# A change to a kernel

A Trainium2 kernel in raw Bass. Each change is traced through the code before it is run; then its result is given, and at the end why.

## The inputs

From the reference program:

~~~python
D_MODEL = 1024
BATCH = 1
SEQ = 512
DEPTH = 1
MIX_WIDTH = D_MODEL
MOBA_WIDTH = MIX_WIDTH // 2
MOBA_HEAD_DIM = 64
MOBA_HEADS = MOBA_WIDTH // MOBA_HEAD_DIM
MOBA_BLOCK = 256
MOBA_TOPK = 3
QUERY_CHUNK = 128
GDN_WIDTH = MIX_WIDTH - MOBA_WIDTH
GDN_HEAD_DIM = 128
GDN_HEADS = GDN_WIDTH // GDN_HEAD_DIM
GDN_CONV = 4
GDN_CHUNK = 64
IN_SPLITS = (MOBA_WIDTH,) * 4 + (GDN_WIDTH,) * 4 + (GDN_HEADS, GDN_HEADS)
IN_WIDTH = sum(IN_SPLITS)
RMS_EPS = 1e-6
NEG_INF = -1e30
A_HEADS = 4
A_DK = 128
A_DV = 128
A_CHUNK = 64
A_QK_W = A_HEADS * A_DK
A_V_W = A_HEADS * A_DV
B_HEADS = 8
B_KV_GROUPS = 2
B_HPG = B_HEADS // B_KV_GROUPS
B_HEAD_DIM = 64
B_Q_W = B_HEADS * B_HEAD_DIM
B_KV_W = B_KV_GROUPS * B_HEAD_DIM
CMP_LEN = 32
CMP_STRIDE = 16
CMP_HIDDEN = 256
SEL_LEN = 64
SEL_TOPK = 16
WINDOW = 512
Q_BLOCK = 128
FORCE_SCORE = 1e4
NEG = -1e30
ROPE_THETA = 500000.0
ROT_DIM = B_HEAD_DIM // 4
D_FF = 4 * D_MODEL
EPS = 1e-6
N_IN = int(sum(IN_SIZES))
def setup_inputs(seed=0):
    out = dict(first_inputs(seed))
    for name, value in second_inputs(seed + 1).items():
        if name != "x":
            out[name + "_2"] = value
    return out
def setup_inputs(seed=0):
    import zlib
    import numpy as np
    out = dict(_drawn_inputs(seed))
    spreads = {}
    factors = {'norm1_g_2': 5.4,
     'lb_param_2': 2.814,
     'hgrn_norm_g_2': 8.0,
     'cmp_pe_k_2': 8.0,
     'cmp_pe_v_2': 38.128,
     'cmp_w1_k_2': 2.87,
     'cmp_w2_k_2': 2.875,
     'norm2_g_2': 14.184,
     'final_g_2': 7.791}
    for name, (base, spread) in spreads.items():
        noise = np.random.default_rng([zlib.crc32(name.encode()), seed]).standard_normal(out[name].shape)
        drawn = base * np.exp(spread * noise) if base else spread * noise
        out[name] = __import__('jax').numpy.asarray(drawn.astype(out[name].dtype))
    for name, factor in factors.items():
        out[name] = (out[name] * factor).astype(out[name].dtype)
    return out
~~~

## The kernel

This version passes the check below. Parts that the changes do not touch are left out, as marked.

~~~python
from contextlib import ExitStack
import numpy as np
import concourse.bass as bass
from concourse import mybir
F32 = mybir.dt.float32
F32R = mybir.dt.float32r
I32 = mybir.dt.int32
ALU = mybir.AluOpType
ACT = mybir.ActivationFunctionType
AX = mybir.AxisListType.X
P = 128
T = 512
NT = T // P
D = 1024
KD = D // P
NC = 512
EPS = 1e-6
# ... lines 18 to 25 left out
UPS = 4
D1_SLABS = 3
Q1_SLABS = 4
O1_SLABS = 2
# ... lines 30 to 32 left out
BR_UNITS = 8
# ... lines 34 to 36 left out
U_DZ = U_D1 + UPS * D1_SLABS
U_Q1 = U_DZ + UPS
U_O1 = U_Q1 + UPS * Q1_SLABS
U_B2 = U_O1 + UPS * O1_SLABS
U_AI = U_B2 + UPS * B2_SLABS
U_Q2 = U_AI + UPS
U_GATE = U_Q2 + UPS * Q2_SLABS
U_BR = U_GATE + UPS * GATE_SLABS
U_O2 = U_BR + BR_UNITS
U_FF = U_O2 + UPS * O2_SLABS
SLAB_D1 = 1
SLAB_DZ = SLAB_D1 + D1_SLABS
SLAB_Q1 = SLAB_DZ + 1
SLAB_O1 = SLAB_Q1 + Q1_SLABS
SLAB_B2 = SLAB_O1 + O1_SLABS
SLAB_AI = SLAB_B2 + B2_SLABS
SLAB_Q2 = SLAB_AI + 1
SLAB_GATE = SLAB_Q2 + Q2_SLABS
# ... lines 55 to 58 left out
U_HALF = UPS * FF1_SLABS + 2 * FF2_UNITS
N_UNITS = U_FF + FF_HALVES * U_HALF
SLAB_END = SLAB_FF + FF_HALVES * SLABS_HALF
RING = 4
# ... lines 63 to 113 left out
def two_blocks(nc, units, consts, params, x, w_ba, norm_post, final_g, positions, pe_kv, w1_kv, w2_kv, out):
# ... lines 115 to 119 left out
    with ctx:
# ... lines 121 to 125 left out
        SMALL = sb("small", [P, 384], F32, 14.5)
# ... lines 127 to 129 left out
        X = sb("residual", [P, NT, D], F32, 48)
        ht_hi = sb("ht_hi", [P, KD, T], F32R, 64)
        ht_lo = sb("ht_lo", [P, KD, T], F32R, 80)
        def const(name):
            a, b = CONST_COLS[name]
            return C[:, a:b]
        def param(name, k=0, n=1):
            a = PARAM_COLS[name][0] + k
            return PAR[:, a:a + n]
        ident = const("ident")
# ... lines 140 to 142 left out
        xn = sb("normalized", [P, NT, D], F32, 160)
# ... lines 144 to 148 left out
        diag = sb("rstd_diagonal", [P, T], F32, 204)
# ... lines 150 to 163 left out
        mixed = sb("mixed", [P, NT, D], F32, 96)
        post_w = sb("norm_post_sb", [P, D], F32, 196)
        acc = [nc.alloc_psum_tensor(f"acc{b}", [P, NC], F32) for b in range(4)]
        aux = [nc.alloc_psum_tensor(f"aux{b}", [P, NC], F32) for b in range(4)]
        consts_in, ident_in, params_in = sem("consts_in"), sem("ident_in"), sem("params_in")
        diag_ready, row_summed, row_ready = sem("diag_ready"), sem("row_summed"), sem("row_ready")
# ... lines 170 to 172 left out
        raw_in = [sem(f"raw_in{j}") for j in range(RING)]
# ... lines 174 to 177 left out
        acc_out = [sem(f"acc_out{b}") for b in range(4)]
        dve = sem("dve_step")
        flipped = sem("flipped")
        flip_hi = sem("flip_hi")
        flip_lo = sem("flip_lo")
# ... lines 183 to 199 left out
        def alone(eng):
            eng.sem_inc(wait_passed, 1)
# ... lines 202 to 206 left out
        def weight_piece(pe, unit, j, b, k0, hi, lo, slab, first, last, tokens_out):
# ... lines 208 to 210 left out
            if first:
                pe.wait_ge(acc_out[b], slab)
            for kk in range(2):
                k = k0 + kk
                cols = slice(b * P, (b + 1) * P)
# ... lines 216 to 233 left out
        def slab_in_pieces(pe, unit, hi, lo, slab, tokens_out, units=UPS):
            at = [0]
            def fill(n):
                for p in range(at[0], min(at[0] + n, 4 * units)):
                    j, b = divmod(p, 4)
                    weight_piece(pe, unit + j, j, b, 2 * j, hi, lo, slab, j == 0, j == units - 1, tokens_out)
                at[0] += n
            return fill
        def wait_bank(eng, b, slab, last_unit):
            if b < 3:
                eng.wait_ge(acc_ready[b], slab + 1)
            else:
                eng.wait_ge(unit_used, last_unit + 1)
        def flip_chunk(pe, source, k, n):
            if n >= 4:
                pe.wait_ge(flip_lo, n - 3)
                pe.wait_ge(flip_hi, n - 3)
            for t in range(NT):
                done = nc.tensor.transpose(aux[k % 4][:, t * P:(t + 1) * P], source(t, k), ident)
            done.then_inc(flipped, 1)
# ... lines 254 to 256 left out
        def residual_chunk(t, k):
            return X[:, t, k * P:(k + 1) * P]
        def weight_unit(pe, unit, j, hi, lo, slab, tokens_out, count):
            pe.wait_ge(flip_lo, count + 2 * j + 2)
            for b in range(4):
                weight_piece(pe, unit + j, j, b, 2 * j, hi, lo, slab, j == 0, j == UPS - 1, tokens_out)
        def opening_slab(pe, unit, slab, tokens_out, count, chunk_ready, rows):
            for k in range(4):
                chunk_ready(k)
                flip_chunk(pe, residual_chunk, k, count + k)
            pe.wait_ge(flip_lo, count + 2)
            fill = slab_in_pieces(pe, unit, ht_hi, ht_lo, slab, tokens_out)
            for k in range(4, KD):
                fill(1)
                chunk_ready(k)
                flip_chunk(pe, residual_chunk, k, count + k)
            weight_unit(pe, unit, 1, ht_hi, ht_lo, slab, tokens_out, count)
            weight_unit(pe, unit, 2, ht_hi, ht_lo, slab, tokens_out, count)
            pe.wait_ge(flip_lo, count + KD)
            pe.wait_ge(consts_in, 16)
            pe.wait_ge(diag_ready, rows + 1)
            nc.tensor.matmul(aux[0][:], const("ones"), diag[:], start=True, stop=True).then_inc(row_summed, 1)
            weight_unit(pe, unit, 3, ht_hi, ht_lo, slab, tokens_out, count)
        def flip_hi_part(act, hi, chunks, count, weight, first=0):
            for k in range(first, chunks):
                act.wait_ge(flipped, count + k + 1)
                nc.scalar.activation(hi[:, k], aux[k % 4][:], ACT.Copy, scale=weight(k)).then_inc(flip_hi, 1)
        def flip_lo_chunk(eng, hi, lo, k, count, weight):
            eng.wait_ge(flip_hi, count + k + 1)
            nc.vector.scalar_tensor_tensor(out=lo[:, k], in0=aux[k % 4][:], scalar=weight(k),
                                           in1=hi[:, k].bitcast(F32), op0=ALU.mult,
                                           op1=ALU.subtract).then_inc(flip_lo, 1)
        def flip_lo_part(eng, hi, lo, chunks, count, weight):
            for k in range(chunks):
                flip_lo_chunk(eng, hi, lo, k, count, weight)
        FLIP1, FLIP_MIXED = 0, KD
        FLIP2 = FLIP_MIXED + KD
        FLIP_A, FLIP_B = FLIP2 + KD, FLIP2 + KD + 4
        FLIP3 = FLIP_B + 4
        def rsqrt(step, v, y, t):
            step(nc.vector.tensor_scalar(y.bitcast(I32), v.bitcast(I32), -0.5, float(0x5f3759df),
# ... lines 298 to 304 left out
        def rstd_diagonal(step):
            for t in range(NT):
                done = nc.vector.tensor_scalar(diag[:, t * P:(t + 1) * P], ident, rstd[:, t:t + 1], None, ALU.mult)
                if t < NT - 1:
                    step(done)
            done.then_inc(diag_ready, 1)
        def rstd_row(eng, rows):
            eng.wait_ge(row_summed, rows + 1)
            nc.vector.tensor_copy(R[:], aux[0][:]).then_inc(row_ready, 1)
            eng.wait_ge(row_ready, rows + 1)
        def small(a, n):
            return SMALL[:, a:a + n]
        ff_scale = small(348, 4)
        ss, rstd, tmp4 = small(0, 4), small(4, 4), small(8, 4)
# ... lines 319 to 325 stand in the diff
        scored = sem("scored")
        biased = sem("biased")
        probs = sem("probs_ready")
        probs_flipped = sem("probs_flipped")
        probs_out = sem("probs_out")
# ... lines 331 to 339 left out
        def attention_on_tensor(pe, first, steps, B, score, values, fill):
            def scores(n):
# ... lines 342 to 349 left out
                score(n, B.scores[n % B.ring][:, :w], slice(t * P, (t + 1) * P), w).then_inc(scored, 1)
            def flip(n):
# ... lines 352 to 354 left out
                for j in range(n % NT + 1):
                    done = nc.tensor.transpose(B.flips[n % len(B.flips)][:, j * P:(j + 1) * P],
                                               B.pr[:, n % B.ring, j * P:(j + 1) * P], ident)
# ... lines 358 to 377 left out
        def attention_on_scalar(act, first, steps, B, beside):
# ... lines 379 to 383 left out
            for n in range(steps + B.lag):
                if n < steps:
# ... lines 386 to 389 left out
                    nc.scalar.activation(B.pr[:, n % B.ring, :w], B.pr[:, n % B.ring, :w], ACT.Exp,
                                         scale=-1.0, bias=nmin[:, m:m + 1],
# ... lines 392 to 395 left out
        def attention_on_vector(eng, first, steps, B, step, stage, parts, opened, bias, gate, result, beside):
# ... lines 397 to 402 left out
            def negate(n):
# ... lines 404 to 408 left out
                nc.vector.tensor_tensor_reduce(
                    out=B.pr[:, n % B.ring, :w], in0=B.scores[n % B.ring][:, :w], in1=bias(n)[:, T - w:],
                    scale=1.0, scalar=3.0e38, op0=ALU.add, op1=ALU.min,
# ... lines 412 to 442 left out
        on = {n: sem(n) for n in names}
# ... lines 444 to 460 left out
        HB = {n: sb(f"hgrn_{n}", [P, T], F32, 160 + 2 * i) for i, n in enumerate(hn)}
# ... lines 462 to 493 left out
        fin_w = sb("final_sb", [P, D], F32, 192)
        sq4 = sb("half_squares", [P, NC], F32, 196)
        last_y = [small(352 + t, 1) for t in range(NT)]
# ... lines 497 to 521 left out
        def hgrn_head_on_tensor(pe, h, fill):
            KD, KT, QL, KL = (HB[f"{n}{h % 2}"] for n in ("KD", "KT", "QL", "KL"))
# ... lines 524 to 529 left out
            for t in range(NT):
                done = nc.tensor.transpose(aux[0][:, t * P:(t + 1) * P], KL[:, t * P:(t + 1) * P], ident)
# ... lines 532 to 534 left out
            for t in range(NT):
                a, m, z = t * P, t * P + CHUNKS, (t + 1) * P
                qd = PB2[:, h]
                nc.tensor.matmul(aux[1][0:CHUNKS, a:m], KD[:, a:m], qd[:, a:m], start=True, stop=True)
                nc.tensor.matmul(aux[1][0:CHUNKS, m:z], KT[:, a:m], qd[:, m:z], start=True, stop=True)
                done = nc.tensor.matmul(aux[1][CHUNKS:P, m:z], KD[:, m:z], qd[:, m:z], start=True, stop=True)
            done.then_inc(on["h_attn"], 1)
            fill(3)
# ... lines 543 to 549 left out
            fill(3)
# ... lines 551 to 558 left out
                    done = nc.tensor.matmul(o, QL[:, t * P:(t + 1) * P], HB["SS"][:, (t - 1) * P:t * P],
                                            start=False, stop=True)
            done.then_inc(on["h_o"], 1)
            if h >= 2:
                for k in range(3):
# ... lines 564 to 571 stand in the diff
                pe.wait_ge(acc_out[b], SLAB_Q2)
            for h in range(HG):
                hgrn_head_on_tensor(pe, h, slab_in_pieces(pe, h * UPS + U_Q2, ht_hi, ht_lo, h + SLAB_Q2, h >= 2))
            fill = slab_in_pieces(pe, U_GATE, ht_hi, ht_lo, SLAB_GATE, False)
            fill(1)
            pe.wait_ge(on["rot_used"], N_ROPED)
            rotate(pe, aux[0], ROPED[-1])
            fill(10)
            for kv in range(2):
# ... lines 581 to 593 left out
                if kv == 0:
                    fill(4)
# ... lines 596 to 598 left out
                    fill(1)
                    pe.wait_ge(flip_lo, FLIP_A + 2)
            pe.wait_ge(flip_lo, FLIP_A + 4)
# ... lines 602 to 661 left out
            fill = slab_in_pieces(pe, U_O2 + UPS, mt_hi, mt_lo, SLAB_O2 + 1, True)
            fill(6)
            for k in range(4):
                for t in range(NT):
                    if k == 0:
                        pe.wait_ge(acc_out[t], SLAB_O2 + 1)
# ... lines 668 to 670 left out
            for k in range(4, KD):
                for t in range(NT):
                    if k == 4:
                        pe.wait_ge(acc_out[t], SLAB_O2 + 2)
# ... lines 675 to 679 left out
            for f in range(FF_HALVES):
# ... lines 681 to 683 left out
                with pe.Fori(0, FF_HALVES - f) as n:
                    weight_slab(pe, n * FF2_UNITS + (f * U_HALF + U_FF + UPS * FF1_SLABS), ff_hi, ff_lo,
                                n + (f * SLABS_HALF + SLAB_FF + FF1_SLABS), True, units=FF2_UNITS,
                                operand=(on["fflo_s"], f * 16 + 1))
            slab, unit, paired = SLAB_END - 1, N_UNITS - FF2_UNITS, FF2_UNITS - 2
# ... lines 689 to 694 left out
        def hgrn_exps_on_scalar(act, h):
# ... lines 696 to 701 left out
            nc.scalar.activation(HB[f"KD{h % 2}"][:], HB["B"][:], ACT.Exp, scale=-1.0).then_inc(on["h_exps"], 1)
# ... lines 703 to 713 left out
            nc.scalar.activation(HB["SQ"][:], aux[3][:], ACT.Square).then_inc(on["h_oa"], 1)
        def act_second(act):
            act.dma_start(pos[:], positions).then_inc(pos_in, 16)
            flip_hi_part(act, ht_hi, 4, FLIP2, lambda k: param("norm1", k))
            act.wait_ge(on["post_done"], 12)
# ... lines 719 to 725 stand in the diff
                act.wait_ge(acc_out[b], SLAB_AI)
            nc.scalar.activation(PB2[:, 4:8], PB2[:, 4:8], ACT.Tanh, scale=0.5).then_inc(on["h_th"], 1)
            act.wait_ge(on["h_th"], 1)
            act.wait_ge(on["lb_done"], 1)
            for h in range(HG):
                nc.scalar.activation(LF[:, h], PB2[:, 4 + h], ACT.Ln, scale=c1[:, h:h + 1],
                                     bias=c2[:, h:h + 1]).then_inc(on["h_lf"], 1)
            hgrn_exps_on_scalar(act, 0)
            hgrn_exps_on_scalar(act, 1)
            for b in range(4):
                wait_bank(act, b, SLAB_AI, U_AI + UPS - 1)
                nc.scalar.activation(VH[:, b], acc[b][:], ACT.Copy, scale=rstd[:, b:b + 1]).then_inc(acc_out[b], 1)
# ... lines 738 to 744 left out
            for h in range(HG):
# ... lines 746 to 748 left out
                for b in range(4):
                    wait_bank(act, b, h + SLAB_Q2, h * UPS + (U_Q2 + UPS - 1))
                    if h >= 2:
                        nc.scalar.activation(PA2[:, h - 1, b], acc[b][:], ACT.Copy,
                                             scale=rstd[:, b:b + 1]).then_inc(acc_out[b], 1)
                    else:
                        nc.scalar.activation(PB2[:, h * 4 + (8 + b)], acc[b][:], ACT.Copy).then_inc(acc_out[b], 1)
# ... lines 756 to 760 left out
            for b in range(4):
                act.wait_ge(acc_out[b], SLAB_GATE)
# ... lines 763 to 801 left out
            def gates_tanh(n, gate, at):
                for b in range(4):
                    act.wait_ge(acc_out[b], SLAB_GATE + n + 1)
                nc.scalar.activation(gate[:, at:at + 4], gate[:, at:at + 4], ACT.Tanh,
                                     scale=0.5).then_inc(on["gate_tanh"], 1)
# ... lines 807 to 812 left out
            flip_hi_part(act, yb_hi, 4, FLIP_B, lambda k: 1.0)
            with act.Fori(0, 2) as s:
                for b in range(4):
                    act.wait_ge(on["m_merged"], s * 4 + (b + 1))
                    nc.scalar.activation(mt_hi[:, s * 4 + b], gate_b[:, s * 4 + b], ACT.Copy, scale=0.5)\
                        .then_inc(on["mt_hi_s"], 1)
            flip_hi_part(act, ht_hi, KD, FLIP3, lambda k: param("norm2", k))
            for t in range(NT):
                act.wait_ge(acc_out[t], SLAB_FF)
                nc.scalar.activation(xn[:, t], X[:, t], ACT.Square,
                                     accum_out=ss[:, t:t + 1]).then_inc(on["x3_squares"], 1)
            with act.Fori(0, FF_HALVES) as f:
                with act.Fori(0, FF1_SLABS) as i:
                    for b in range(4):
                        act.wait_ge(on["fflo_s"], f * 16 + i * 4 + 1)
                        wait_bank(act, b, f * SLABS_HALF + i + SLAB_FF, f * U_HALF + i * UPS + (U_FF + UPS - 1))
                        nc.scalar.activation(ff_r[:, b], acc[b][:], ACT.Relu).then_inc(acc_out[b], 1)
                    for b in range(4):
# ... lines 831 to 848 stand in the diff
            V = nc.vector
            def mean_root(squares):
                eng.wait_ge(squares, NT)
                step(V.tensor_scalar(ss, ss, 1.0 / D, EPS, ALU.mult, ALU.add))
                rsqrt(step, ss, rstd, tmp4)
            def rotary_tables():
# ... lines 855 to 857 left out
                step(V.tensor_scalar(ang, turns, const("inv_freq"), None, ALU.mult))
                for s, quarter in ((0, 0.25), (1, 0.0)):
                    red = rope[:, s]
                    step(V.tensor_scalar(turns, ang, float(1 / (2 * np.pi)), quarter, ALU.mult, ALU.add))
# ... lines 862 to 864 left out
                    for part in TWO_PI_PARTS[1:]:
                        step(V.scalar_tensor_tensor(out=red, in0=turns, scalar=-float(part), in1=red,
                                                    op0=ALU.mult, op1=ALU.add))
                    if s == 0:
                        step(V.tensor_scalar(red, red, float(np.pi / 2), None, ALU.add))
                    done = V.tensor_scalar(red, red, 3.1415925, -3.1415925, ALU.min, ALU.max)
# ... lines 871 to 882 stand in the diff
                    wait_bank(eng, b, i + SLAB_B2, i * UPS + (U_B2 + UPS - 1))
                    V.tensor_tensor(PB2[:, i * 4 + b], acc[b][:], R[:], ALU.mult).then_inc(acc_out[b], 1)
            feature_slab_out(0)
            V.tensor_tensor(c1, param("lb", 0, 4), param("lb", 4, 4), ALU.subtract).then_inc(on["lb_in"], 1)
            eng.wait_ge(on["lb_tanh"], 1)
# ... lines 888 to 893 left out
            for b in range(4):
                eng.wait_ge(acc_out[b], SLAB_AI)
# ... lines 896 to 907 left out
            def hgrn_gates_on_vector(h):
                B, E, KD, KT, QL, KL = HB["B"], HB["E"], *(HB[f"{n}{h % 2}"] for n in ("KD", "KT", "QL", "KL"))
# ... lines 910 to 940 left out
            def hgrn_head_on_vector(h):
# ... lines 942 to 962 left out
                V.tensor_reduce(heads(h_ss)[:, :, one], HB["SQ"][:].rearrange("p (t d) -> p t d", t=NT),
                                AX, ALU.add).then_inc(on["h_summed"], 1)
            hgrn_gates_on_vector(0)
            hgrn_gates_on_vector(1)
            for h in range(HG):
# ... lines 968 to 974 left out
                if h == 2:
                    for b in range(4):
                        eng.wait_ge(acc_out[b], SLAB_Q2 + 2)
# ... lines 978 to 1012 left out
            def scale_gate(n, b, gate, at):
                wait_bank(eng, b, SLAB_GATE + n, U_GATE + UPS * n + UPS - 1)
                V.tensor_tensor(gate[:, at + b], acc[b][:], R[:], ALU.mult).then_inc(acc_out[b], 1)
# ... lines 1016 to 1076 left out
            def branch_a_out(s, b):
# ... lines 1078 to 1081 left out
                V.scalar_tensor_tensor(out=chunk, in0=chunk, scalar=1.0, in1=acc[b][:], op0=ALU.add,
                                       op1=ALU.mult).then_inc(acc_out[b], 1)
# ... lines 1084 to 1109 left out
            with eng.Fori(0, 2) as s:
                for b in range(4):
                    both = gate_b[:, s * 4 + b]
                    wait_bank(eng, b, s + (SLAB_BR + 2), s * 2 + (U_BR + 5))
                    V.scalar_tensor_tensor(out=TM[:, b % 2], in0=both, scalar=1.0, in1=acc[b][:], op0=ALU.add,
                                           op1=ALU.mult).then_inc(acc_out[b], 1)
                    eng.wait_ge(acc_out[b], s + (SLAB_BR + 3))
# ... lines 1117 to 1120 left out
            def add_to_residual(slab, last_unit, n, scale=None):
                for b in range(4):
                    wait_bank(eng, b, slab, last_unit)
                    cols = X[:, b, n * NC:(n + 1) * NC] if isinstance(n, int) else X[:, b, bass.ts(n, NC)]
                    if scale is None:
                        V.tensor_tensor(cols, cols, acc[b][:], ALU.add).then_inc(acc_out[b], 1)
                    else:
                        V.scalar_tensor_tensor(out=cols, in0=acc[b][:], scalar=scale[:, b:b + 1], in1=cols,
                                               op0=ALU.mult, op1=ALU.add).then_inc(acc_out[b], 1)
            for i in range(O2_SLABS):
                add_to_residual(i + SLAB_O2, i * UPS + (U_O2 + UPS - 1), i)
                for k in range(4 * i, 4 * i + 4):
                    flip_lo_chunk(eng, ht_hi, ht_lo, k, FLIP3, lambda k: param("norm2", k))
            mean_root(on["x3_squares"])
            step(V.tensor_tensor(ff_scale, rstd, rstd, ALU.mult))
            for f in range(FF_HALVES):
                with eng.Fori(0, FF1_SLABS) as i:
                    for b in range(4):
                        eng.wait_ge(acc_out[b], f * SLABS_HALF + i + (SLAB_FF + 1))
                        V.tensor_tensor(ff_s[:, b], ff_r[:, b], ff_r[:, b], ALU.mult).then_inc(on["square_s"], 1)
                    for b in range(4):
                        eng.wait_ge(on["ffhi_s"], f * 16 + i * 4 + (b + 1))
                        V.tensor_tensor(ff_lo[:, i * 4 + b], ff_s[:, b], ff_hi[:, i * 4 + b].bitcast(F32),
                                        ALU.subtract).then_inc(on["fflo_s"], 1)
                with eng.Fori(0, FF_HALVES - f) as n:
# ... lines 1146 to 1154 stand in the diff
            new = slice(NC, D)
            def add_half(t):
# ... lines 1157 to 1182 stand in the diff
                sp.wait_ge(on["final_s"], t + 1)
                sp.wait_ge(on["final_n"], t + 1)
                sp.dma_start(rows[:, t], xn[:, t]).then_inc(stored, 16)
            sp.wait_ge(stored, 16 * NT)
        block = ctx.enter_context(nc.Block())
        @block.sync
        def _(sp):
            rows = x.rearrange("(t p) d -> p t d", p=P)
            def columns_in(q):
                cols = slice(q * 2 * P, (q + 1) * 2 * P)
                sp.dma_start(X[:, :, cols], rows[:, :, cols]).then_inc(x_in[q], 16)
            def unit_in(j):
                sp.dma_start(raw[:, j].rearrange("p k n -> p (k n)"), units[j]).then_inc(raw_in[j], 16)
# ... lines 1196 to 1201 left out
            sp.wait_ge(x_in[2], 16)
            unit_in(2)
            sp.wait_ge(x_in[3], 16)
            sp.dma_start(C[:, P:], consts[:, P:]).then_inc(consts_in, 16)
            unit_in(3)
            sp.dma_start(wba[:].rearrange("p k n -> p (k n)"), w_ba).then_inc(small_in, 16)
            keys_first = U_O1 // RING + 1
            def units_in(first, last):
                with sp.Fori(first, last) as i:
                    for j in range(RING):
                        sp.wait_ge(w_split, i * RING + (j - RING + 1))
                        sp.dma_start(raw[:, j].rearrange("p k n -> p (k n)"),
                                     units[i * RING + j]).then_inc(raw_in[j], 16)
            units_in(1, keys_first)
            for pair in range(4):
                sp.wait_ge(on["k_split_1"], pair + 1)
                turned = others_turned if pair else first_turned
                sp.dma_start(kt1[0:DH, pair].bitcast(F32), ks1[DH:P, pair].bitcast(F32)).then_inc(turned, 16)
                sp.dma_start(kt1[DH:P, pair].bitcast(F32), ks1[0:DH, pair].bitcast(F32)).then_inc(turned, 16)
            units_in(keys_first, N_UNITS // RING)
            sp_rest(sp)
        @block.gpsimd
        def _(pool):
            def split(unit, i, j, reused, pieces):
# ... lines 1226 to 1232 left out
                if pieces == 1:
                    done = nc.gpsimd.tensor_tensor(w_lo[:, slot], raw[:, j], w_hi[:, slot].bitcast(F32), ALU.subtract)
                else:
                    for kk in range(2):
                        for first in (0, NC // 2):
                            cols = slice(first, first + NC // 2)
# ... lines 1239 to 1244 stand in the diff
                    pool.wait_ge(biased, MOBA + NT * (head + 1))
                    nc.gpsimd.tensor_scalar(bias[:], bias[:], 0.25, None, ALU.mult).then_inc(alibi_scaled, 1)
                    t = head - 2
                    if t >= 0:
                        if t == 0:
                            pool.wait_ge(on["go_rs_ready"], 1)
                        nc.gpsimd.tensor_tensor(GO[:, t], GO[:, t], spread(go_rs[:, t * HG:(t + 1) * HG], DG),
                                                ALU.mult).then_inc(on["go_scaled"], 1)
                        pool.wait_ge(on["go_scaled"], t + 1)
                        nc.gpsimd.tensor_tensor(DZ[:, t], DZ[:, t], GO[:, t].rearrange("p h d -> p (h d)"),
# ... lines 1255 to 1265 stand in the diff
                for h in range(HG):
                    done = nc.tensor.matmul(bank[:, h * P:(h + 1) * P], left(h), right(h), start=start, stop=stop)
                return done
            pe.wait_ge(on["tg_ready"], n + 1)
            nc.tensor.matmul(aux[0][:], const("ones"), G["TG"][:], start=True, stop=True)
            nc.tensor.matmul(aux[1][:], const("ones"), G["IB"][:], start=True, stop=True).then_inc(on["row_sums"], 1)
            fill(1)
# ... lines 1273 to 1276 left out
            fill(5)
            pe.wait_ge(on["u0"], n + 1)
            for h in range(HG):
                done = nc.tensor.transpose(aux[0][:, h * P:(h + 1) * P], G["U"][:, h], ident)
            done.then_inc(on["t0"], 1)
            fill(1)
            pe.wait_ge(on["t0_out"], n + 1)
            for m in range(6):
# ... lines 1285 to 1289 left out
                fill(1)
# ... lines 1291 to 1298 left out
            fill(1)
# ... lines 1300 to 1315 left out
        def _(pe):
            for count in (*acc_ready, scored):
                pe.sem_inc(count, 1)
# ... lines 1319 to 1329 left out
            fill = slab_in_pieces(pe, U_DZ, ht_hi, ht_lo, SLAB_DZ, True)
# ... lines 1331 to 1347 left out
            nc.tensor.matmul(aux[2][:, 16:32], const("ones"), gcol, start=True,
                             stop=True).then_inc(on["gate_cols"], 1)
            fill(2)
            pe.wait_ge(on["gate_done"], 1)
            for by_token in (False, True):
                with pe.Fori(2 * by_token, 2 * by_token + 2) as n:
                    fill = slab_in_pieces(pe, n * UPS + U_Q1, ht_hi, ht_lo, n + SLAB_Q1, by_token)
                    delta_tile_on_tensor(pe, n, fill)
            for b in range(4):
                pe.wait_ge(acc_out[b], SLAB_O1)
# ... lines 1358 to 1374 left out
        def delta_tile_on_scalar(act, n):
# ... lines 1376 to 1385 left out
            nc.scalar.activation(G["WN"][:], aux[0][:], ACT.Copy, scale=-1.0).then_inc(on["wn_out"], 1)
# ... lines 1387 to 1389 left out
        def _(act):
            for count in (*acc_out, on["conv_silu"]):
                act.sem_inc(count, 1)
# ... lines 1393 to 1398 left out
            for t in range(NT):
                nc.scalar.activation(xn[:, t], X[:, t], ACT.Square,
                                     accum_out=ss[:, t:t + 1]).then_inc(on["x_squares"], 1)
# ... lines 1402 to 1411 left out
            nc.scalar.activation(heads(beta), bv[:, :, 0:4], ACT.Tanh, scale=0.5).then_inc(on["ba_tanh"], 1)
            nc.scalar.activation(nega, param("a_log", 0, HG), ACT.Exp).then_inc(on["ba_tanh"], 1)
            nc.scalar.activation(t32[:, 0:16], t32[:, 0:16], ACT.Exp, scale=-1.0).then_inc(on["ba_exps"], 1)
            act.wait_ge(on["ba_exps"], 1)
            nc.scalar.activation(t32[:, 16:32], t32[:, 0:16], ACT.Ln, bias=1.0).then_inc(on["sp_log"], 1)
# ... lines 1417 to 1427 left out
            for b in range(4):
                wait_bank(act, b, SLAB_DZ, U_DZ + UPS - 1)
                nc.scalar.activation(DZ[:, b], acc[b][:], ACT.Silu, scale=rstd[:, b:b + 1]).then_inc(acc_out[b], 1)
# ... lines 1431 to 1435 left out
            def tile_on_scalar(n, by_token):
                delta_tile_on_scalar(act, n)
                for b in range(4):
                    wait_bank(act, b, n + SLAB_Q1, n * UPS + (U_Q1 + UPS - 1))
                    if by_token:
                        nc.scalar.activation(PA[:, n + -2, b], acc[b][:], ACT.Copy,
                                             scale=rstd[:, b:b + 1]).then_inc(acc_out[b], 1)
                    else:
                        nc.scalar.activation(PB[:, n * 4 + (12 + b)], acc[b][:], ACT.Copy).then_inc(acc_out[b], 1)
# ... lines 1445 to 1452 left out
            for b in range(4):
                act.wait_ge(acc_out[b], SLAB_O1)
            nc.scalar.activation(Z1, Z1, ACT.Silu).then_inc(on["z_silu"], 1)
            nc.scalar.activation(small(364, 1), rstd[:, 0:1], ACT.Exp, scale=0.0)
            squares_of_tile(NT - 1)
            act.wait_ge(on["o_out"], NT + 1)
# ... lines 1459 to 1470 stand in the diff
            step = Steps(eng, dve)
            for count in (values_used, on["g_reduced"], on["o_out"], on["rot_used"], on["h_summed"],
                          on["mt_lo_s"], on["fflo_s"]):
                eng.sem_inc(count, 1)
            V = nc.vector
            def row_norm(squares, n, width):
                step(V.tensor_scalar(ss, ss, 1.0 / width, EPS, ALU.mult, ALU.add))
                rsqrt(step, ss, rstd, tmp4)
            eng.wait_ge(params_in, 16)
            for k in range(4):
                flip_lo_chunk(eng, ht_hi, ht_lo, k, FLIP1, lambda k: param("norm_pre", k))
            eng.wait_ge(on["x_squares"], NT)
            row_norm(ss, NT, D)
            eng.wait_ge(ident_in, 16)
            rstd_diagonal(step)
            for k in range(4, KD):
                flip_lo_chunk(eng, ht_hi, ht_lo, k, FLIP1, lambda k: param("norm_pre", k))
# ... lines 1488 to 1496 left out
            for i in step.loop(3, 12):
                for b in range(4):
                    wait_bank(eng, b, i + SLAB_D1, i * UPS + (U_D1 + UPS - 1))
                    V.tensor_tensor(PB[:, i * 4 + b], acc[b][:], R[:], ALU.mult).then_inc(acc_out[b], 1)
                for b in range(4):
                    eng.wait_ge(acc_out[b], i + (SLAB_D1 + 1))
# ... lines 1503 to 1537 left out
            for n in range(8):
                eng.wait_ge(on["g_copy"] if n < 4 else on["g_square"], n + 1 if n < 4 else n - 3)
                V.tensor_reduce(sums[:, n // 4, :, n % 4], sq[:], AX, ALU.add).then_inc(on["g_reduced"], 1)
# ... lines 1541 to 1556 left out
            def delta_tile_on_vector(n, beside, after_solved, last):
# ... lines 1558 to 1570 left out
                V.tensor_tensor(G["U"][:], each_head(ident), G["MA0"][:], ALU.subtract).then_inc(on["u0"], 1)
# ... lines 1572 to 1598 left out
                    step(V.tensor_tensor(G["S"][:], G["S"][:], spread(egl[:, four], DG), ALU.mult))
                    step(V.tensor_tensor(G["S"][:], G["S"][:], as_heads(aux[3]), ALU.add))
# ... lines 1601 to 1632 left out
            for b in range(4):
                eng.wait_ge(acc_out[b], SLAB_Q1 + 2)
            def open_attention(n):
# ... lines 1636 to 1641 left out
                step(V.tensor_copy(alibi[0][:], const("alibi")))
                step(V.tensor_scalar(alibi[1][:], const("alibi"), 0.5, None, ALU.mult))
# ... lines 1644 to 1649 left out
            def beside(n):
                if n == 2:
                    squares_summed(NT - 1, slice((NT - 1) * HG, NT * HG))
                if n == 3:
                    eng.wait_ge(on["z_silu"], 1)
                if n == 5:
                    step(V.tensor_scalar(go_ss, go_ss, 1.0 / DG, EPS, ALU.mult, ALU.add))
                    rsqrt(step, go_ss, go_rs, t32[:, 0:16])
                    eng.sem_inc(on["go_rs_ready"], 1)
            attention_on_vector(eng, MOBA, STEPS, moba_banks, step, moba_stage, 5, 5, moba_bias, None,
# ... lines 1660 to 1683 stand in the diff
    import concourse.bacc as bacc
    from concourse.bass_utils import run_bass_kernel_spmd
    a = {k: np.asarray(v) for k, v in inputs.items()}
    w, w2 = a["w_in"][0], a["w_in_2"][0]
    q2 = w2[:, 2048:2560].reshape(D, 2, 4, DH).transpose(0, 2, 1, 3).reshape(D, NC)
    kv = w2[:, 2560:3328]
    gate = w2[:, 3352:5400]
    at = lambda m, *starts: [m[:, c:c + NC] for c in starts]
    slabs = at(w, 2048, 2560, 3072, 3584, 0, 512, 1024, 1536)
    slabs += at(a["w_out"][0], 0, NC)
# ... lines 1694 to 1697 left out
    slabs += at(gate, 0, NC, D, D + NC)
    slabs += at(a["w_br_a_2"][0], 0, NC) + at(a["w_br_b_2"][0], 0, NC)
    slabs += [a["w_out_2"][0][:, n:n + NC] for n in (0, NC)]
    for f in range(FF_HALVES):
        half = slice(f * FF // 2, (f + 1) * FF // 2)
        slabs += [a["w_ff1_2"][0][:, half][:, i * NC:(i + 1) * NC] for i in range(FF1_SLABS)]
        slabs += [a["w_ff2_2"][0][half, n:n + NC] for n in (0, NC)]
# ... lines 1705 to 1709 left out
    put("norm1", by_partition(a["norm1_g_2"][0]))
# ... lines 1711 to 1741 left out
~~~

## The check

Each version is built for the chip and then run in the instruction-level simulator with its race detector on. The run must end, and the outputs must be finite and agree with the reference within bounds. A version can fail by a data race, a semaphore race, a deadlock, NaN or inf, wrong values, a read of memory that it has not written, or a refusal by the build. The simulator fills memory that was never written with NaN and refuses most reads of bytes that still belong to an earlier tile.

## Change 1, to the kernel above

~~~diff
--- before.py
+++ after.py
@@ -319,7 +319,7 @@
         beta, gcol, ba, rkq, ssq = small(16, 16), small(32, 16), small(48, 32), small(80, 32), small(112, 32)
         eg, egl, dl, c_bk = small(144, 16), small(160, 16), small(176, 16), small(192, 16)
         c_kbg, c_kdec, c_rq = small(208, 16), small(224, 16), small(240, 16)
-        half_ss = small(340, 8)
+        half_ss, eps_col, deviation = small(340, 8), small(365, 1), small(366, 4)
         go_ss, go_rs, t32, nega = small(272, 16), small(288, 16), small(304, 32), small(336, 4)
         nmin, psum_, rs8 = small(0, 16), small(48, 16), small(80, 16)
         q_staged = sem("q_staged")
@@ -564,8 +564,36 @@
                     rotate(pe, aux[k], ROPED[3 * (h - 2) + k])
             fill(6)
         def pe_second(pe):
-            opening_slab(pe, U_B2, SLAB_B2, False, FLIP2,
-                         lambda k: pe.wait_ge(on["post_done"], (4, 8, 12, 12)[k // 2]), 1)
+            pe.wait_ge(flip_hi, FLIP2 - 2)
+            pe.wait_ge(flip_lo, FLIP2 - 2)
+            for t in range(NT):
+                pe.wait_ge(on["post_done"], t + 1)
+                for k in range(2):
+                    done = nc.tensor.transpose(aux[k][:, t * P:(t + 1) * P], residual_chunk(t, k), ident)
+                    if t == NT - 1:
+                        done.then_inc(flipped, 1)
+            fill = slab_in_pieces(pe, U_B2, ht_hi, ht_lo, SLAB_B2, False)
+            pe.wait_ge(flip_lo, FLIP2 + 2)
+            fill(2)
+            pe.wait_ge(on["post_done"], 2 * NT)
+            flip_chunk(pe, residual_chunk, 2, FLIP2 + 2)
+            flip_chunk(pe, residual_chunk, 3, FLIP2 + 3)
+            fill(2)
+            pe.wait_ge(on["post_done"], 3 * NT)
+            flip_chunk(pe, residual_chunk, 4, FLIP2 + 4)
+            flip_chunk(pe, residual_chunk, 5, FLIP2 + 5)
+            pe.wait_ge(flip_lo, FLIP2 + 4)
+            for k in (6, 7):
+                fill(1)
+                flip_chunk(pe, residual_chunk, k, FLIP2 + k)
+            fill(2)
+            pe.wait_ge(flip_lo, FLIP2 + 6)
+            fill(4)
+            pe.wait_ge(flip_lo, FLIP2 + 8)
+            fill(1)
+            pe.wait_ge(diag_ready, 2)
+            nc.tensor.matmul(aux[0][:], const("ones"), diag[:], start=True, stop=True).then_inc(row_summed, 1)
+            fill(3)
             weight_slab(pe, U_B2 + UPS, ht_hi, ht_lo, SLAB_B2 + 1, False)
             weight_slab(pe, U_AI, ht_hi, ht_lo, SLAB_AI, True)
             for b in range(4):
@@ -719,7 +747,14 @@
             for t in range(NT):
                 nc.scalar.activation(xn[:, t], X[:, t], ACT.Square,
                                      accum_out=ss[:, t:t + 1]).then_inc(on["x2_squares"], 1)
-            flip_hi_part(act, ht_hi, KD, FLIP2, lambda k: param("norm1", k), first=4)
+                if t == 1:
+                    flip_hi_part(act, ht_hi, 6, FLIP2, lambda k: param("norm1", k), first=4)
+                if t == 2:
+                    flip_hi_part(act, ht_hi, 7, FLIP2, lambda k: param("norm1", k), first=6)
+            flip_hi_part(act, ht_hi, KD, FLIP2, lambda k: param("norm1", k), first=7)
+            act.wait_ge(on["x2_squares"], NT)
+            nc.scalar.activation(deviation, ss, ACT.Sqrt, scale=1.0 / D,
+                                 bias=eps_col).then_inc(on["x2_squares"], 1)
             act.wait_ge(on["lb_in"], 1)
             nc.scalar.activation(c1, c1, ACT.Tanh, scale=0.5).then_inc(on["lb_tanh"], 1)
             for b in range(4):
@@ -831,18 +866,24 @@
                         act.wait_ge(on["square_s"], f * 16 + i * 4 + (b + 1))
                         nc.scalar.activation(ff_hi[:, i * 4 + b], ff_s[:, b], ACT.Copy).then_inc(on["ffhi_s"], 1)
             act.dma_start(fin_w[:], final_g).then_inc(fin_in, 16)
+            nc.scalar.activation(small(364, 1), rstd[:, 0:1], ACT.Sqrt, scale=0.0)
             def squares_of_half(n, t):
                 act.wait_ge(acc_out[t], SLAB_END - 1 + n)
                 nc.scalar.activation(sq4[:], X[:, t, n * NC:(n + 1) * NC], ACT.Square,
                                      accum_out=half_ss[:, 4 * n + t:4 * n + t + 1]).then_inc(on["x4_squares"], 1)
-                act.wait_ge(on["x4_squares"], n * NT + t + 1)
-            for t in range(NT):
-                squares_of_half(0, t)
-            for t in range(NT):
-                squares_of_half(1, t)
+                act.wait_ge(on["x4_squares"], n * (NT + t) + t + 1)
+            def first_half_scaled(t):
                 act.wait_ge(on["last_scale"], t + 1)
                 nc.scalar.activation(xn[:, t, 0:NC], xn[:, t, 0:NC], ACT.Copy,
                                      scale=last_y[t]).then_inc(on["final_s"], 1)
+            for t in range(NT):
+                squares_of_half(0, t)
+            for t in range(NT):
+                squares_of_half(1, t)
+                nc.scalar.activation(deviation[:, t:t + 1], half_ss[:, 4 + t:5 + t], ACT.Sqrt, scale=1.0 / D,
+                                     bias=half_ss[:, t:t + 1]).then_inc(on["x4_squares"], 1)
+                if t:
+                    first_half_scaled(t - 1)
         TWO_PI_PARTS = (6.28125, 2029.0 / 2 ** 20, 2 * np.pi - 6.28125 - 2029.0 / 2 ** 20)
         ROUND = 1.5 * 2 ** 23
         def dve_second(eng, step):
@@ -871,12 +912,11 @@
                     if s == 0:
                         step(done)
                 done.then_inc(on["trig_in"], 1)
-            for k in range(2, 4):
+            for k in range(2, KD):
                 flip_lo_chunk(eng, ht_hi, ht_lo, k, FLIP2, lambda k: param("norm1", k))
-            mean_root(on["x2_squares"])
+            eng.wait_ge(on["x2_squares"], NT + 1)
+            step(V.reciprocal(rstd, deviation))
             rstd_diagonal(step)
-            for k in range(4, KD):
-                flip_lo_chunk(eng, ht_hi, ht_lo, k, FLIP2, lambda k: param("norm1", k))
             rstd_row(eng, 1)
             def feature_slab_out(i):
                 for b in range(4):
@@ -1146,9 +1186,8 @@
                     add_to_residual(f * SLABS_HALF + n + (SLAB_FF + FF1_SLABS),
                                     f * U_HALF + n * FF2_UNITS + (U_FF + UPS * FF1_SLABS + FF2_UNITS - 1), n, ff_scale)
             eng.wait_ge(fin_in, 16)
-            step(V.tensor_scalar(fin_w[:], fin_w[:], -1.0 / 8192, None, ALU.mult))
             eng.wait_ge(on["x4_squares"], NT)
-            step(V.tensor_scalar(half_ss[:, 0:4], half_ss[:, 0:4], D * EPS, None, ALU.add))
+            step(V.tensor_scalar(half_ss[:, 0:4], half_ss[:, 0:4], 1.0 / D, EPS, ALU.mult, ALU.add))
             for t in range(NT):
                 eng.wait_ge(acc_out[t], SLAB_END - 1)
                 step(V.tensor_tensor(xn[:, t, 0:NC], X[:, t, 0:NC], fin_w[:, 0:NC], ALU.mult))
@@ -1157,26 +1196,19 @@
                 wait_bank(eng, t, SLAB_END - 1, N_UNITS - 1)
                 V.scalar_tensor_tensor(out=X[:, t, new], in0=acc[t][:], scalar=ff_scale[:, t:t + 1], in1=X[:, t, new],
                                        op0=ALU.mult, op1=ALU.add).then_inc(acc_out[t], 1)
-            def root(t):
-                v, h, y = ss[:, t:t + 1], tmp4[:, t:t + 1], last_y[t]
-                eng.wait_ge(on["x4_squares"], NT + t + 1)
-                step(V.tensor_scalar(v, half_ss[:, t:t + 1], half_ss[:, 4 + t:5 + t], 1.0 / D, ALU.add, ALU.mult))
-                step(V.tensor_scalar(y.bitcast(I32), v.bitcast(I32), -0.5, float(0x5f3759df),
-                                     ALU.mult, ALU.add))
-                for three in (3.0, 12.0, 768.0):
-                    step(V.scalar_tensor_tensor(out=h, in0=v, scalar=y, in1=y, op0=ALU.mult, op1=ALU.mult))
-                    done = V.scalar_tensor_tensor(out=y, in0=h, scalar=-three, in1=y, op0=ALU.add, op1=ALU.mult)
-                    if three < 768.0:
-                        step(done)
-                done.then_inc(on["last_scale"], 1)
-            add_half(0)
-            for t in range(NT):
-                root(t)
-                if t < NT - 1:
-                    add_half(t + 1)
+            def scaled(t):
+                eng.wait_ge(on["x4_squares"], NT + 2 * t + 2)
+                V.reciprocal(last_y[t], deviation[:, t:t + 1]).then_inc(on["last_scale"], 1)
                 eng.wait_ge(on["last_scale"], t + 1)
                 V.scalar_tensor_tensor(out=xn[:, t, new], in0=X[:, t, new], scalar=last_y[t], in1=fin_w[:, new],
                                        op0=ALU.mult, op1=ALU.mult).then_inc(on["final_n"], 1)
+            for t in range(NT):
+                add_half(t)
+                if t:
+                    scaled(t - 1)
+            scaled(NT - 1)
+            step(V.tensor_scalar(xn[:, NT - 1, 0:NC], xn[:, NT - 1, 0:NC], last_y[NT - 1], None, ALU.mult))
+            eng.sem_inc(on["final_s"], 1)
         def sp_rest(sp):
             rows = out.rearrange("(t p) d -> p t d", p=P)
             for t in range(NT):
@@ -1239,6 +1271,8 @@
                             done = nc.gpsimd.tensor_tensor(w_lo[:, slot, kk, cols], raw[:, j, kk, cols],
                                                            w_hi[:, slot, kk, cols].bitcast(F32), ALU.subtract)
                 done.then_inc(w_split, 1)
+            def after_mid_norm():
+                pool.wait_ge(on["post_done"], NT)
             def beside_attention():
                 for head in range(H1 - 2):
                     bias = alibi[head % 2]
@@ -1255,11 +1289,14 @@
                                                 ALU.mult).then_inc(on["go_done"], 1)
             for j in range(RING):
                 split(j, 0, j, j >= PARTS, 1)
-            for first, last, pieces in ((UPS, U_O1, 4), (U_O1, U_O1 + RING, 4), (U_O1 + RING, U_O2, 4), (U_O2, N_UNITS, 1)):
+            for first, last, pieces in ((UPS, U_O1, 4), (U_O1, U_O1 + RING, 4), (U_O1 + RING, U_B2, 4), (U_B2, U_B2 + RING, 4),
+                                          (U_B2 + RING, U_O2, 4), (U_O2, N_UNITS, 1)):
                 with pool.Fori(first // RING, last // RING) as i:
                     for j in range(RING):
                         if first == U_O1 and j == PARTS:
                             beside_attention()
+                        if first == U_B2 and j == 1:
+                            after_mid_norm()
                         split(i * RING + j, i, j, True, pieces)
         def delta_tile_on_tensor(pe, n, fill):
             def per_head(bank, left, right, start=True, stop=True):
@@ -1459,12 +1496,18 @@
             act.dma_start(post_w[:], norm_post).then_inc(post_in, 16)
             attention_on_scalar(act, MOBA, STEPS, moba_banks, lambda n: None)
             flip_hi_part(act, ht_hi, KD, FLIP_MIXED, lambda k: param("gdn_norm") if k >= 4 else 1.0)
+            nc.scalar.activation(small(364, 1), rstd[:, 0:1], ACT.Sqrt, scale=0.0)
             for n in range(O1_SLABS):
                 for b in range(4):
                     wait_bank(act, b, n + SLAB_O1, n * UPS + (U_O1 + UPS - 1))
                     nc.scalar.activation(xn[:, b, n * NC:(n + 1) * NC], acc[b][:], ACT.Square,
                                          accum_out=half_ss[:, 4 * n + b:4 * n + b + 1])\
                         .then_inc(on["mixed_squares"], 1)
+                    if n:
+                        act.wait_ge(acc_out[3], SLAB_O1 + 1)
+                        act.wait_ge(on["mixed_squares"], 4 + 2 * b + 1)
+                        nc.scalar.activation(deviation[:, b:b + 1], half_ss[:, 4 + b:5 + b], ACT.Sqrt, scale=1.0 / D,
+                                             bias=half_ss[:, b:b + 1]).then_inc(on["mixed_squares"], 1)
             act_second(act)
         @block.vector
         def _(eng):
@@ -1660,24 +1703,28 @@
                                 lambda n: Z1[:, n % NT, n // NT * DH:(n // NT + 1) * DH], beside)
             flip_lo_part(eng, ht_hi, ht_lo, KD, FLIP_MIXED, lambda k: param("gdn_norm") if k >= 4 else 1.0)
             eng.wait_ge(post_in, 16)
-            for n in range(O1_SLABS):
-                cols = slice(n * NC, (n + 1) * NC)
-                for b in range(4):
-                    eng.wait_ge(on["mixed_squares"], 4 * n + b + 1)
-                    V.tensor_tensor(mixed[:, b, cols], acc[b][:], post_w[:, cols], ALU.mult)\
-                        .then_inc(acc_out[b], 1)
-            step(V.tensor_reduce(ss, half_ss.rearrange("p (n t) -> p t n", n=2), AX, ALU.add))
-            row_norm(ss, NT, D)
-            for first, last in ((0, 256), (256, 512), (512, 1024)):
+            step(V.memset(eps_col, EPS))
+            for b in range(4):
+                eng.wait_ge(on["mixed_squares"], b + 1)
+                if b == 3:
+                    step(V.tensor_scalar(half_ss[:, 0:4], half_ss[:, 0:4], 1.0 / D, EPS, ALU.mult, ALU.add))
+                V.tensor_tensor(mixed[:, b, 0:NC], acc[b][:], post_w[:, 0:NC], ALU.mult).then_inc(acc_out[b], 1)
+            def residual_part(t, first, last):
+                V.scalar_tensor_tensor(out=X[:, t, first:last], in0=mixed[:, t, first:last], scalar=rstd[:, t:t + 1],
+                                       in1=X[:, t, first:last], op0=ALU.mult,
+                                       op1=ALU.add).then_inc(on["post_done"], 1)
+            for t in range(NT):
+                wait_bank(eng, t, SLAB_O1 + 1, U_O1 + 2 * UPS - 1)
+                step(V.tensor_tensor(mixed[:, t, NC:], acc[t][:], post_w[:, NC:], ALU.mult))
+                eng.wait_ge(on["mixed_squares"], 4 + 2 * t + 2)
+                V.reciprocal(rstd[:, t:t + 1], deviation[:, t:t + 1]).then_inc(acc_out[t], 1)
+                eng.wait_ge(acc_out[t], SLAB_B2)
+                residual_part(t, 0, 256)
+            for k in range(2):
+                flip_lo_chunk(eng, ht_hi, ht_lo, k, FLIP2, lambda k: param("norm1", k))
+            for first, last in ((256, 512), (512, 1024)):
                 for t in range(NT):
-                    if first == 0:
-                        eng.wait_ge(acc_out[t], SLAB_B2)
-                    V.scalar_tensor_tensor(out=X[:, t, first:last], in0=mixed[:, t, first:last], scalar=rstd[:, t:t + 1],
-                                           in1=X[:, t, first:last], op0=ALU.mult,
-                                           op1=ALU.add).then_inc(on["post_done"], 1)
-                if first == 256:
-                    for k in range(2):
-                        flip_lo_chunk(eng, ht_hi, ht_lo, k, FLIP2, lambda k: param("norm1", k))
+                    residual_part(t, first, last)
             eng.wait_ge(on["post_done"], 12)
             dve_second(eng, step)
 def kernel(**inputs):
~~~

### Trace

1. Hunks in order.
- `small(...)`: adds `eps_col` at column 365 and `deviation` at 366..369 of the 384-column SMALL.
- `pe_second`: opens slab B2 by hand. Touches aux[0..3], `post_done`, `flip_hi`, `flip_lo`, `diag_ready`.
- `act_second`: interleaves squares with flips, adds a Sqrt and a fifth `x2_squares` increment.
- Scalar tail: adds a dummy Sqrt, new `x4_squares` numbering, and Sqrt into `deviation`. `first_half_scaled` runs for tiles 0..2.
- `dve_second`: flip_lo 2..7 come first, then the reciprocal.
- Vector tail: half_ss and fin_w scaling, `scaled`, and tile 3's first half with `eng.sem_inc(on["final_s"], 1)`.
- Pool: adds `after_mid_norm` and splits the unit ranges.
- Scalar, mid norm: Sqrt beside the squares on `mixed_squares`.
- Vector, mid norm: `eps_col` memset, new loops, reciprocal into `rstd`, `post_done`.

2. PE opening. KD=8, so FLIP_MIXED=8 and FLIP2=16. The waits are for 14. aux[0] and aux[1] last held chunks 12 and 13, so count 14 frees both. Tile t's transposes wait for `post_done` t+1, and DVE issues the 0:256 parts in order t=0..3. `flipped` rises on the t=3 transposes, k=0 then k=1. Chunks 18 and 19 wait for 15 and 16, which frees aux[2] and aux[3]. Chunks 20 and 21 wait for 17 and 18.

3. Do the fills cover the slab? 2+2+1+1+2+4+1+3 = 16 pieces. Piece 4 (unit 1, k=2,3) follows flip_lo FLIP2+4. Piece 8 follows +6, and piece 12 follows +8. The count and operands agree. The ones matmul reuses aux[0] after flip_lo 24, so chunk 4 has been read.

4. Can this opening deadlock? DVE issues 4 `post_done`, then flip_lo 0 and 1, which need flip_hi 17 and 18. ACT does those at the top of `act_second`, from PE transposes needing only `post_done` 4. DVE then goes to 8 and 12. ACT waits for 12, squares t=0,1, then needs `flipped` 21 and 22. PE gives those after `post_done` 12 and flip counts 17 and 18. Chunk 22 needs flip_lo 19, which follows `post_done` 12. DVE waits for `x2_squares` 5 only after flip_lo 7, and ACT's Sqrt follows flip_hi 7. No cycle appears in the printed lines.

5. Pool. U_B2-(U_O1+RING) = 8-4 = 4, one trip. The wait for `post_done` 4 stands before unit U_B2+1. Those four increments need O1's units and acc banks, all split earlier. PE needs only unit U_B2 for its first pieces. No cycle.

6. Mid norm counts. `mixed_squares` is 1..4 for n=0. For n=1 the Square gives 5+2b and the Sqrt 6+2b. ACT waits for 4+2b+1, and DVE waits for 4+2t+2. The bias half_ss[:,b] is rescaled by a `step` before DVE's b=3 product, whose increment makes acc_out[3] SLAB_O1+1. ACT waits for exactly that. The formula is sqrt(s1/D + (s0/D + EPS)), which matches. `eps_col` is stepped before all this, and ACT reads it only after `post_done` 12.

7. Bank reads in the second O1 slab. Formerly DVE waited for the Square of the bank before reading it. Now `wait_bank(eng, t, SLAB_O1 + 1, ...)` is the only wait before `tensor_tensor(mixed[:, t, NC:], acc[t][:], ...)`. ACT's Square of acc[t] waits for the same event. Are the two reads ordered? No line orders them. The Trainium skill's PSUM page counts a ScalarE read against a VectorE read in one bank and quadrant as a collision. The bytes themselves are only read, so a detector of memory hazards has no write to pair. Whether the simulator applies the bank rule to two reads is not shown. This stays as a possible B.

8. Is the bank released too early? acc_out[t] rises on the reciprocal, after count 6+2t, so both readers are done. `residual_part` reads mixed 0:256 and rstd after acc_out[t] reaches SLAB_B2. It is covered.

9. `dve_second`: ACT's Sqrt waits for `x2_squares` 4 and makes 5, DVE waits for NT+1, and the reciprocal is stepped before the diagonal. `deviation` was last read before `post_done` 12. This closes.

10. Tail counts. For n=1 ACT waits for 4+t+t+1 = 5, 7, 9, 11, and Sqrt makes 6, 8, 10, 12. DVE waits for NT+2t+2 = 6..12. half_ss 0:4 is stepped before `add_half`, and ACT's second squares wait for acc_out[t] = SLAB_END, raised by `add_half(t)`. fin_w loses -1/8192 together with the -3, -12, -768 factors, so the scale agrees.

11. `final_s`. ACT increments it for tiles 0, 1, 2: `first_half_scaled(t-1)` at t=1, 2, 3. DVE makes the fourth: `scaled(3)`, then the stepped tensor_scalar on xn[:,3,0:NC], then `eng.sem_inc(on["final_s"], 1)`. SP waits for `final_s` >= t+1 and stores tile t. Can SP's wait for 3 be met by another set than ACT's three?
 - ACT at t=3: Square, wait 11, Sqrt (makes 12), wait `last_scale` 3, Copy of tile 2, increment.
 - DVE: wait `x4_squares` 12, reciprocal, wait `last_scale` 4, product, tensor_scalar, increment.
 - ACT's tile 0 and tile 1 copies precede Sqrt 3 in its queue, so DVE's increment comes after those two.
 - ACT's tile 2 copy is issued after Sqrt 3. No DVE line waits for `final_s` or for anything ACT does after count 12.

12. Does another wait close it? SP also waits for `final_n` 3, which is DVE's own earlier work and says nothing of ACT's Copy. So `final_s` can stand at 3 through tile 0, tile 1 and DVE's increment. SP may then send xn[:,2] while ACT still scales its first half. The wait for 4 is sound, as it needs all four. The wait for 3 is not. ACT usually wins on time, since DVE has three further instructions, but that is timing, not order.

13. Remaining operands. Reciprocal and tensor_scalar on [P,1] and [P,512] SBUF fp32 are ordinary. The dummy Sqrts read rstd column 0, already written as nmin or rstd. Other users of columns 365..369 in the left-out lines cannot be seen.

14. Weighing. Opening, pool and norm arithmetic hold. Two openings remain: two unordered reads of one PSUM bank, earlier in the run but without a write, and `final_s` raised by two unordered engines where SP's wait for 3 can be met by either. The second is a defect of order on every schedule and needs no bank model. The forecast is a semaphore race on `final_s`, with the bank conflict as the alternative.

Verdict before the run: it fails with a semaphore race (chance of passing: 22 in 100).

### Result

The version failed with a data race.

~~~text
PsumBankConflict: PSUM bank conflict (core 0): Activation READ(acc0) and the earlier DVE READ(acc0) both use PSUM bank 0, partitions 0-31, and nothing orders them: the earlier instruction is DVE instruction #458 and engine Activation is only synchronized with DVE instructions through #457.
Prior Instruction I-8377 : DVE TensorTensor wait:S[acc_ready0]>=11 out=[dt.float32@mixed_95_set+512:[[4096, 128], [1, 512]]] in=[dt.float32@acc0_set:[[512, 128], [1, 512]], dt.float32@norm_post_sb_96_set+512:[[1024, 128], [1, 512]]] op=AluOpType.mult  update:S[dve_step]++1
Current Instruction I-6577 : ACT Activation wait:S[acc_ready0]>=11 out=[dt.float32@normalized_61_set+512:[[4096, 128], [1, 512]], dt.float32@small_52_set+344:[[384, 128], [1, 1]]] in=[dt.float32@acc0_set:[[512, 128], [1, 512]], 0, 1, 0] func=ActivationFunctionType.Square  update:S[mixed_squares]++1
~~~

## Trying a fix

Step 7 found it: DVE I-8377 (#458) and ACT's Square I-6577 both wait only for `acc_ready0` 11; ACT knows DVE through #457. DVE needs the Square's count, 4+2t+1, before its product. Steps 11-12's `final_s` fault remains: DVE must wait for ACT's three.

~~~diff
--- before.py
+++ after.py
@@ -1209,4 +1209,5 @@
             scaled(NT - 1)
             step(V.tensor_scalar(xn[:, NT - 1, 0:NC], xn[:, NT - 1, 0:NC], last_y[NT - 1], None, ALU.mult))
+            eng.wait_ge(on["final_s"], NT - 1)
             eng.sem_inc(on["final_s"], 1)
         def sp_rest(sp):
@@ -1715,5 +1716,5 @@
                                        op1=ALU.add).then_inc(on["post_done"], 1)
             for t in range(NT):
-                wait_bank(eng, t, SLAB_O1 + 1, U_O1 + 2 * UPS - 1)
+                eng.wait_ge(on["mixed_squares"], 4 + 2 * t + 1)
                 step(V.tensor_tensor(mixed[:, t, NC:], acc[t][:], post_w[:, NC:], ALU.mult))
                 eng.wait_ge(on["mixed_squares"], 4 + 2 * t + 2)
~~~

The Square of bank t makes `mixed_squares` 5+2t and itself follows the bank's last matmul, so the new wait orders DVE after both. ACT's Squares need only DVE's first-half products, so no cycle arises. At the tail ACT's three copies need `last_scale` 1 to 3, all raised before DVE waits for 3. The remaining risk is a fault in the opening or tail that the early stop hid, or a clash in left-out lines. Chance of passing: 77 in 100.

The patched version passed the check.

The run confirms that the patched version meets the check; it was not run on a chip. The second hunk of the patch restores an order of the two reads and cures the reported fault. No run tested the `final_s` hunk alone. "DVE must wait for ACT's three" is too strong: a separate count for tile 3's first half would also do.

## Why change 1 failed

The deciding rule is that two engines may not use one PSUM bank and quadrant unordered, reads against reads included. The message reports a breach of it and the Trainium skill's PSUM page states it. Before the change, `eng.wait_ge(on["mixed_squares"], 4 * n + b + 1)` stood before every product. For `final_s`, an increment that a wait did not count must be ordered after the wait or after the increments counted.

By the skill's page a run on a chip is harmed when the reads overlap: the chip raises `PSUM_COLLISION`, status 1004, and the readers mostly get wrong data. No chip run of this version is shown.

The trace in hindsight. Step 7 found the exact pair and then weakened it: "The bytes themselves are only read, so a detector of memory hazards has no write to pair." That assumed the check covers only bytes, although the same step cites the page that counts two reads as a collision.

Step 14 then ranked the tail above it as needing "no bank model", although the mid norm runs far earlier. With both faults lacking order, the first one met should have led.

The `final_s` argument in steps 11 and 12 holds by the code, but the failing run stopped before the tail, so no run showed that fault. In the patched version Vector still raises `final_s`, but only after it has waited for NT - 1, which only Scalar's three copies can supply. Its increment is therefore ordered after those that SP's wait for 3 counts.

To carry over. When a change removes or replaces a wait that ordered two engines' accesses to one PSUM bank and quadrant, check that the two accesses are still ordered; reads by ScalarE and VectorE that nothing orders conflict there without any write.
